# A change to a kernel

A Trainium2 kernel in raw Bass. Each change is traced through the code before it is run; then its result is given, and at the end why.

## The inputs

From the reference program:

~~~python
D_MODEL = 1024
BATCH = 1
SEQ = 256
DEPTH = 2
CTX_LEN = 256
GRID_W = 64
N_MIXERS = 2
N_HEADS = 8
HEAD_DIM = 64
V_DIM = 2 * HEAD_DIM
QK_WIDTH = N_HEADS * 2 * HEAD_DIM
V_WIDTH = N_HEADS * V_DIM
ROPE_THETA = 10000.0
ROPE_PAIRS = HEAD_DIM // 4
N_FOURIER_GROUPS = 4
FOURIER_GROUP = D_MODEL // N_FOURIER_GROUPS
D_FF = 2816
N_MOD = 9
Q_BLOCK = 128
EPS = 1e-6
N_ATTN_LAYERS = (DEPTH + N_MIXERS - 1) // N_MIXERS
N_FOURIER_LAYERS = DEPTH // N_MIXERS
DEPTH_2 = 1
CHUNK = 64
SB_BLOCK = 128
SB_HEADS = 8
SB_HEAD_DIM = 64
SB_WIDTH = SB_HEADS * SB_HEAD_DIM
RET_HEADS = 8
RET_QK_DIM = 64
RET_V_DIM = 128
RET_QK_WIDTH = RET_HEADS * RET_QK_DIM
RET_V_WIDTH = RET_HEADS * RET_V_DIM
IN_COLS = 3 * SB_WIDTH + 2 * RET_QK_WIDTH + 2 * RET_V_WIDTH
N_BRANCHES = 2
ROPE_BASE = 10000.0
N_GROUPS = 4
EXPERTS_PER_GROUP = 4
N_EXPERTS = N_GROUPS * EXPERTS_PER_GROUP
TOP_K_IN_GROUP = 2
D_FF_EXPERT = 512
_drawn_inputs = setup_inputs
def setup_inputs(seed=0):
    out = dict(first_inputs(seed))
    for name, value in second_inputs(seed + 1).items():
        if name != "x":
            out[name + "_2"] = value
    return out
def setup_inputs(seed=0):
    import zlib
    import numpy as np
    out = dict(_drawn_inputs(seed))
    spreads = {}
    factors = {'attn_q_g': 3.68,
     'attn_k_g': 4.026,
     'attn_lam_q1': 3.816,
     'attn_lam_k1': 5.071,
     'attn_lam_q2': 3.929,
     'attn_lam_k2': 8.0,
     'norm_mix_g_2': 2.679,
     'b_gate_2': 6.304,
     'ret_norm_g_2': 5.062,
     'norm_ffn_g_2': 3.184,
     'b_group_router_2': 4.149,
     'b_expert_router_2': 4.061,
     'norm_final_g_2': 2.841}
    for name, (base, spread) in spreads.items():
        noise = np.random.default_rng([zlib.crc32(name.encode()), seed]).standard_normal(out[name].shape)
        drawn = base * np.exp(spread * noise) if base else spread * noise
        out[name] = __import__('jax').numpy.asarray(drawn.astype(out[name].dtype))
    for name, factor in factors.items():
        out[name] = (out[name] * factor).astype(out[name].dtype)
    return out
~~~

## The kernel

This version passes the check below. Parts that the changes do not touch are left out, as marked.

~~~python
from contextlib import ExitStack
import numpy as np
import concourse.bass as bass
from concourse import mybir
F32 = mybir.dt.float32
F32R = mybir.dt.float32r
ALU = mybir.AluOpType
ACT = mybir.ActivationFunctionType
AX_X = mybir.AxisListType.X
P = 128
D = 1024
KD = D // P
SEQ = 256
# ... lines 14 to 19 left out
U = 4
HEADS = 8
# ... lines 22 to 26 left out
MOD_FIRST = 3 * D // MOD_W
# ... lines 28 to 46 left out
FOURIER_GROUPS = 4
# ... lines 48 to 65 left out
PAIR_DOWN = 2 * DOWN_SLABS
PAIRS = N_EXPERTS // 2
SMALL = 4
ROOT_MEAN = 1.0 / 32
assert ROOT_MEAN ** 2 * D == 1.0
MIX = 5
QUART = 6
QUARTER = P // 4
HALF = P // 2
MIX_FROM = 2 * P + HALF
XG_SLOTS = 4 * P
# ... lines 77 to 83 stand in the diff
TILES = 4
TILE = P // TILES
K_BATCHES = HEADS // TILES
K_SPREAD_BANK = ((5, 2, 3, 6), (7, 2, 3, 6))
EARLY_UNITS = 10
UNITS = 2 * HEADS
TURN_BANK = (6, 7, 4, 5)
Z_AT = (1, 9, 17, 26)
SOFT_AT = (2, 10, 19, 27)
SUM_AT = (5, 13, 22, 30)
# ... lines 94 to 100 stand in the diff
RG_AT = 44
RET_SUM_AT = 43
ROOT_AT = 43
SPREAD_AT = (45, 47)
RET_SCALE = {45: (0, 1), 46: (2, 3), 47: (4, 5), 48: (6, 7)}
RET_GATE_AT = 45
HEAD_BATCHES = HEADS // TILES
HEAD_PAIRS = HEADS // 2
RET_BESIDE = 6
DECAY_AT = RET_AT - 2 + 2 * U
DEC_W = SEQ + P
# ... lines 112 to 119 left out
CONST = {}
_at = 0
for _name, _n in (("ident", P), ("ones", P), ("row_sums", 2 * ROW_BATCH), ("quad_sums", ROW_TILES * ROW_BATCH), ("one_row", 44), ("first", 4), ("blk64", P), ("after", P),
                  ("half_sums", K_BATCHES * TILE), ("head_sums", HEAD_BATCHES * TILE), ("keep", DEC_W), ("cosA", SEQ), ("sinA", SEQ), ("cosB", SEQ), ("sinB", SEQ)):
# ... lines 124 to 137 left out
def make_constants():
# ... lines 139 to 151 left out
    before = (i[:, None] < i[None, :]).astype(np.float32)
# ... lines 153 to 169 left out
    put("cosA", np.cos(ang.astype(np.float64)))
    put("sinA", np.where((i % 64 < 32)[:, None], -1.0, 1.0) * np.sin(ang.astype(np.float64)))
    freq32 = (np.float32(10000.0) ** (-(np.arange(32, dtype=np.float32)) / 32)).astype(np.float32)
    ang = (t[None, :].astype(np.float32) * freq32[i % 32][:, None]).astype(np.float32)
    put("cosB", np.cos(ang.astype(np.float64)))
    put("sinB", np.where((i % 64 < 32)[:, None], -1.0, 1.0) * np.sin(ang.astype(np.float64)))
# ... lines 176 to 183 left out
    dft_d = np.concatenate([np.cos(a), np.sin(a), np.cos(angles(n, np.array([P]))), np.zeros((256, 1))], 1) / 16
    a = angles(n, np.arange(SPEC_W))
    dft_n = np.concatenate([np.cos(a), -np.sin(a)], 1) / 16
# ... lines 187 to 217 left out
def stream():
    def ffn(name):
        for t, size in enumerate(THIRDS):
# ... lines 221 to 233 left out
    yield "rq", 1, KD
    yield "sbv", 1, KD
    yield "rk", 1, KD
# ... lines 237 to 242 left out
def build(nc, t, out):
    ph = phases()
    names = [s[0] for s in stream()]
    def next_nk(name):
        i = names.index(name) + 1
        return ph[names[i]][2] if i < len(names) else 0
    with ExitStack() as ctx:
# ... lines 250 to 319 left out
        x_rstd = [sb(f"x_rstd{i}", 4 * BOTH, at=at) for i, at in enumerate((region, region + 4 * KD * BOTH))]
# ... lines 321 to 328 left out
        A = At(region)
        QKW = SEQ + BOTH
        qk = A("qk", HEADS * QKW)
# ... lines 332 to 335 left out
        k_turned = sb("k_turned", TILES * SEQ, at=rv_at)
# ... lines 337 to 346 left out
        tq = A("tq", QKW)
        tr = A("tr", QKW)
# ... lines 349 to 353 left out
        A = At(region)
# ... lines 355 to 361 left out
        A = At(region)
# ... lines 363 to 365 left out
        rq = A("rq", 4 * SEQ)
        rk = A("rk", 4 * SEQ)
# ... lines 368 to 378 left out
        A = At(region)
# ... lines 380 to 402 left out
        assert CONST["cosA"][0] + KD * P == N_CONST
        xg_mix = sb("xg_mix", KD * P, at=cst_at + 4 * CONST["cosA"][0])
        raw_more = sb("raw_more", U * SLOT, at=nhi_at)
        ps = ctx.enter_context(nc.psum_tensor("ps", [P, 8 * 512], F32))
        def bank(b, n=512, first=0, parts=slice(0, P)):
            return ps[parts, 512 * b + first:512 * b + first + n]
        rope_table = cst[:, CONST["cosA"][0]:CONST["cosA"][0] + 2 * SEQ]
# ... lines 410 to 414 left out
        evacuated = sem("evacuated")
# ... lines 416 to 439 left out
        head_shifted = in_x
        def times_shifted(n):
            return 32 + 16 * TILES * (n // TILES + 1)
        ret_shifted = in_x[0:2]
        def times_ret_shifted(j):
            return times_shifted(2 * HEADS - 1) + 2 * 16 * TILES * (j // 2 + 1)
        x_squared = sem("x_squared")
        in_vec = sem("in_vec")
        in_const = sem("in_const")
# ... lines 449 to 468 left out
        def tn(name, n=0):
            if name not in TINY:
                TINY[name] = (sum(w for _, w in TINY.values()), n)
# ... lines 472 to 526 left out
        split_no = {i: q for q, i in enumerate(SPLIT)}
# ... lines 528 to 570 left out
        def y_sent(b, n):
            return 2 * Y_ORDER.index(b) + n + 1
# ... lines 573 to 576 left out
        def const(name, cols_=None):
            at, n = CONST[name]
            return cst[:, at:at + (n if cols_ is None else cols_)]
# ... lines 580 to 604 left out
        def value_bank(n):
            return {UNITS - 4: 1, UNITS - 3: 4, UNITS - 2: 5}.get(n, 2)
# ... lines 607 to 610 left out
        def root_rows(h):
            return qk[:, h * QKW + SEQ:h * QKW + 2 * SEQ]
# ... lines 613 to 615 left out
        def q_pair(h):
            slot = (h + 2) % Q_RING
            return q_pairs[:, slot * 2 * SEQ:(slot + 1) * 2 * SEQ]
# ... lines 619 to 623 left out
        def turned_ret(j, i):
            return nt[:, (2 * (j % 2) + i) * SEQ:(2 * (j % 2) + i + 1) * SEQ]
        def tile_sums(h):
            return const("head_sums")[:, TILE * (h // TILES):TILE * (h // TILES + 1)]
# ... lines 628 to 676 left out
        def turned_tokens(x, g):
            at = g * BOTH + H_COLS.start
            return x[0:P - 1, at + SEQ:at:-1]
        def shift_column(rest):
            return nhi[:, :].rearrange("p (k n) -> p k n", k=KD)[:, :, BOTH + rest:BOTH + rest + 1]
        def shift_of(c, s):
            at = 72 * c + 24 * s
            return modc[:, at:at + KD].unsqueeze(2)
        S = {}
        def stage_sem(name):
            if name not in S:
# ... lines 688 to 694 stand in the diff
                     "rot_done", "z_done", "sp_done", "lk_done", "suf_done",
                     "arg_done", "w_exp", "sbo_done", "sb_hi", "sb_lo",
                     "rs_done", "rw_done", "ro_done", "ro_spread", "ro_sq", "ro_ss", "ro_var", "ro_rstd", "ro_full", "ro_hi", "ro_lo",
                     "gate_raw", "gate_done", "mix_full", "mix_hi", "mix_lo",
                     "xt_turned", "xt_sq", "xt_hi", "xt_lo", "rt_ps", "rt_max", "rt_onehot", "rt_counts",
                     "rt_order", "rt_place", "rt_exp", "rt_e2", "rt_weights", "ws_ps", "ws_ready", "sm_ps", "sm_done",
                     "g_ps", "g_hi", "g_lo", "m_silu", "m_hidden", "m_turned", "mh_hi_done", "mh_lo_done",
                     "yo_hi", "yo_lo", "sc_done", "x_added", "ys_added", "fin_out"):
            stage_sem(name)
        def vector_rows():
            pairs = []
# ... lines 706 to 708 left out
                              ("ret_norm", t["ret_norm_g_2"]), ("b_gate", t["b_gate_2"])):
                n = src.shape[0] * src.shape[1] // P
                pairs.append((vrow[VEC[name]:VEC[name] + n, 0:P], src.rearrange("a (k p) -> (a k) p", p=P)))
            for half in range(2):
                for name, src in (("q_g", t["attn_q_g"]), ("k_g", t["attn_k_g"])):
                    pairs.append((vrow[VEC[name]:VEC[name] + 1, 64 * half:64 * half + 64], src))
            pairs.append((vrow[VEC["sub_g"]:VEC["sub_g"] + 1, 0:P], t["attn_sub_g"]))
            for l in range(2):
                pairs.append((vrow[0:72, (1 + l) * P:(2 + l) * P], t["b_mod"][l, :].rearrange("(k p) -> k p", p=P)))
            return pairs
        beside0 = ph["rq"][0]
# ... lines 720 to 725 stand in the diff
                sp.dma_start(dst.rearrange("p (k n) -> p k n", k=KD), k128(t["w_mod"][l])[:, :, bass.ds(m * MOD_W, MOD_W)]).then_inc(landed_, 16)
            def slab(r, u, nk, src, first=False):
                if not first:
                    sp.wait_ge(lo_ready, U * (r - 1) + u + 1)
                sp.dma_start(raw[:, u * SLOT:u * SLOT + nk * P].rearrange("p (k n) -> p k n", k=nk), src).then_inc(landed[u], 16)
            def cols_of(w, c):
                return k128(w)[:, :, bass.ds(c * P, P)]
            def first_slab(u):
                slab(0, u, KD, cols_of(t["ffn1_w_gu"][0], u // 2 + (D_FF // P if u % 2 else 0)), first=True)
            def first_unit(m):
                mod_unit(0, UNIT_ORDER[m], mod_early[m][:, :], slot_landed[m])
            for i, src in enumerate((t["ctx"], t["x"])):
# ... lines 738 to 751 left out
            def shift_ret(j):
                sp.wait_ge(evacuated, U * ph["rk"][0] + j + 1)
                if j >= 2:
                    sp.wait_ge(S["rot_done"], 2 * (j - 1))
                for i, x in enumerate((rq, rk)):
                    shift(turned_ret(j, i), x[:, j * SEQ:(j + 1) * SEQ], ret_shifted[j % 2])
            def shifts_ret(name):
                def before(c):
                    T = beside_at(name) + c
                    if T in RET_SHIFT_AT:
                        shift_ret(RET_SHIFT_AT.index(T))
# ... lines 763 to 800 left out
            def late_units(js):
                for j in js:
# ... lines 803 to 806 left out
                    l, m, dst, landed_, _ = row_unit(MOD_FIRST + j)
                    mod_unit(l, m, dst[:, :], landed_)
            def ffn(name, w_gu, w_d, mods=False, ahead=None):
                at = 0
                for th, size in enumerate(THIRDS):
                    if ahead:
                        ahead(th)
                    r0, rounds, _ = ph[f"{name}.up{th}"]
# ... lines 815 to 830 left out
                    r0, rounds, _ = ph[f"{name}.down{th}"]
                    for i in range(rounds):
                        for u in range(U):
                            c = U * i + u
                            if mods and th == len(THIRDS) - 1:
                                late_units({KD - 2: (0, 1), KD - 1: (2, 3)}.get(c, ()))
# ... lines 837 to 841 left out
            def plain(name, w, c0, nk=KD, after=None, before=None):
                r0, rounds, _ = ph[name]
                for i in range(rounds):
                    for u in range(U):
                        c = c0 + U * i + u
                        if before:
                            before(U * i + u)
                        slab(r0 + i, u, nk, k128(w)[:, :, c * P:(c + 1) * P])
                        if after:
                            after(U * i + u)
            w = t["attn_w_qkv"][0]
            def late_loads(c):
                late_units({1: (4,), 2: (5,), 3: (6, 7)}.get(c, ()))
                if c == 3:
                    sp.wait_ge(mod_summed, QUADS)
                    sp.dma_start(cst[:, N_CONST_FIRST:N_CONST], t["consts"][:, N_CONST_FIRST:]).then_inc(in_const, 16)
                    sp.dma_start(head_rows[:, :], t["head_rows"]).then_inc(in_const, 16)
            def shift_k(h):
                sp.wait_ge(evacuated, U * ph["k"][0] + h + 1)
                if h >= TILES:
                    sp.wait_ge(S["qk_roped"], h - TILES + 1)
                g = h % TILES
# ... lines 864 to 869 stand in the diff
            plain("q", w, 0, before=shift_k)
            sp.wait_ge(evacuated, 4 * ph["k"][0])
            sp.wait_ge(mod_first_done, len(BATCH_BANK))
            for i, name in enumerate(("attn_lam_q1", "attn_lam_k1", "attn_lam_q2", "attn_lam_k2")):
                sp.dma_start(lamv[:, 64 * i:64 * i + 64], t[name][0:1, :].to_broadcast([P, 64])).then_inc(S["in_lam"], 16)
            sp.dma_start(half_rows[:, :], t["half_rows"]).then_inc(S["in_lam"], 16)
            plain("v", w, 2 * KD, before=shift_q)
            plain("wo", t["attn_w_o"][0], 0)
            def waves(th):
                if th == 1:
                    sp.wait_ge(evacuated, 4 * ph["l0f2.up0"][0])
# ... lines 881 to 889 left out
            for name, c0 in (("sbq", 0), ("sbk", 4), ("rq", 12), ("sbv", 8), ("rk", 16), ("rv", 20)):
# ... lines 891 to 930 left out
            def up_load(t_, c, b):
                w = expert_rows(t["w_exp_gate_2"] if c < 4 else t["w_exp_up_2"], t_, b)
                if t_ == b == 0 and c < 2:
                    for j, half_landed in enumerate((slot_landed[c], landed[0] if c else S["in_dft"])):
# ... lines 935 to 966 left out
        @block.scalar
        def _(act):
            link_at = [0]
            def link(ins):
                link_at[0] += 1
                ins.then_inc(act_link, 1)
                act.wait_ge(act_link, link_at[0])
# ... lines 974 to 978 left out
            def plain(name, side=None, squares=None, mods=None, late=None, ahead=None):
                r0, rounds, nk = ph[name]
                def body(i, last):
                    for u in range(U):
                        if mods is not None:
                            if i == u == 0:
                                mod_scale(r0 - mods, 0, r0 - mods)
                            if U * i + u + 1 < U * rounds:
                                mod_scale(r0 - mods + i + (u + 1) // U, (u + 1) % U, r0 - mods + i)
                        if squares and i == 0 and u == 0:
                            nc.scalar.activation(rootc[:, :], epsc[:, :], ACT.Sqrt)
                        n_k = next_nk(name) if last else nk
                        final = squares and last and u == U - 1
                        if ahead:
                            ahead(U * i + u)
                        if n_k and not final:
                            split_hi(i + (r0 + 1), u, n_k)
                        if squares:
                            square(squares[0], squares[1], U * i + u, U * (r0 + i) + u + 1)
                        if late:
                            late_hi(late, U * i + u)
                        if n_k and final:
                            split_hi(i + (r0 + 1), u, n_k)
                        if side:
                            side(U * i + u)
                if side or ahead or squares or mods is not None:
                    for i in range(rounds):
                        body(i, i == rounds - 1)
                else:
                    run(act, rounds, body)
# ... lines 1009 to 1053 left out
            def ffn(name, T, squares=None, mods=False, late=None, norm=None):
                for th, size in enumerate(THIRDS):
# ... lines 1056 to 1104 left out
            def norm_hi(s, T, shift, between=None):
                for k in range(KD):
# ... lines 1107 to 1109 left out
                    for j, (b, at) in enumerate(zip(shift(k), (T - SEQ, 0))):
# ... lines 1111 to 1119 left out
            act.dma_start(cst[:, 0:N_CONST_FIRST], t["consts"][:, 0:N_CONST_FIRST]).then_inc(in_const, 16)
            for dst, src in vector_rows():
                act.dma_start(dst, src).then_inc(in_vec, 16)
            for i, junk in enumerate((sq, nt, sg, hf)):
# ... lines 1124 to 1133 left out
            def first_hi(k):
                if k in BATCH_FIRST:
                    act.wait_ge(first_gain, BATCH_FIRST.index(k) + 1)
# ... lines 1137 to 1165 left out
            def k_square(h):
                act.wait_ge(S["k_copied"], h + 1)
# ... lines 1168 to 1171 left out
            def q_square(h):
# ... lines 1173 to 1176 left out
                if 2 <= h < Q_RING:
                    act.wait_ge(S["qk_roped"], 2 * (h + 1))
                if h >= Q_RING:
                    act.wait_ge(S["qk_roped"], HEADS + h - Q_RING + 1)
                nc.scalar.activation(q_pair(h)[:, 0:SEQ], bank(h % U, SEQ), ACT.Copy, scale=col("q_g")).then_inc(evacuated, 1)
            def k_root():
                act.wait_ge(S["qk_var"], 2)
                nc.scalar.activation(tq[:, 0:BOTH], tr[:, 0:BOTH], ACT.Sqrt).then_inc(S["qk_rstd"], 1)
            def q_root():
                act.wait_ge(S["qk_var"], 4)
                nc.scalar.activation(tq[:, BOTH:BOTH + 4 * HEADS], tr[:, BOTH:BOTH + 4 * HEADS], ACT.Sqrt, scale=1.0 / 64).then_inc(S["qk_rstd"], 1)
# ... lines 1188 to 1205 left out
            act.wait_ge(S["qk_rstd"], 2)
            def exps(n):
                act.wait_ge(S["max_done"], n + 1)
                if n >= 2:
                    act.wait_ge(S["at_done"], n - 1)
                for c in range(2):
                    ti = 2 * (n % 2) + c
                    nc.scalar.activation(ee[:, ti * BOTH:(ti + 1) * BOTH], bank(4 + ti), ACT.Exp, bias=mx[:, ti:ti + 1],
                                         scale=q_scale(n)[:, c:c + 1], accum_out=rsum[:, ti:ti + 1]).then_inc(S["exp_done"], 1)
# ... lines 1215 to 1221 left out
            def o_square(n):
                act.wait_ge(S["o_copied"], n + 1)
                h, q = n // 2, n % 2
                nc.scalar.activation(qk[:, h * QKW + q * P:h * QKW + (q + 1) * P], unit_tokens(n), ACT.Square, accum_out=tr[:, n:n + 1]).then_inc(S["on_sq"], 1)
# ... lines 1226 to 1295 left out
            def beside(T):
# ... lines 1297 to 1300 left out
                for c in range(4):
                    if T == Z_AT[c]:
# ... lines 1303 to 1307 left out
                        nc.scalar.activation(wk(0), wk(1), ACT.Ln, bias=const("ones", 1)).then_inc(S["sp_done"], 1)
# ... lines 1309 to 1311 left out
                for p in range(HEAD_PAIRS):
# ... lines 1313 to 1336 left out
            for name in ("rq", "sbv", "rk", "rv", "gates", "sbout", "rg"):
# ... lines 1338 to 1377 left out
            def hidden_hi(t_, blocks):
                for b in blocks:
                    act.wait_ge(S["m_turned"], blocks_before(t_) + turn_order(t_).index(b) + 1)
                    turned = turned_of(b).rearrange("p (q n) -> p q n", q=4) if b == QUART else turned_of(b)
                    nc.scalar.activation(mh_of(0, t_, b), turned, ACT.Copy).then_inc(S["mh_hi_done"], 1)
# ... lines 1383 to 1461 left out
        @block.vector
        def _(dve):
            link_at = [0]
            def link(ins):
                link_at[0] += 1
                ins.then_inc(dve_link, 1)
                dve.wait_ge(dve_link, link_at[0])
# ... lines 1469 to 1483 left out
            def plain(name, evac, mods=None, side=None, squares=None, late=None, first=None):
                r0, rounds, nk = ph[name]
                def body(i, last):
                    for u in range(U):
                        if mods is not None:
                            mod_job(i + r0 - mods, u)
                        dve.wait_ge(slab_done, U * i + (U * r0 + u + 1))
                        evac(u, U * i + u)
                        if late and U * i + u:
                            late_lo(late, U * i + u - 1)
                        if squares and U * i + u >= 2:
                            add_square(squares[0], squares[1], U * i + u - 1)
                        if first:
                            first(U * i + u)
                        n_k = next_nk(name) if last else nk
                        if n_k and not (squares and last and u == U - 1):
                            split_lo(i + (r0 + 1), u, n_k)
                        if side:
                            side(U * i + u)
                if mods is not None or side or squares or first:
                    for i in range(rounds):
                        body(i, i == rounds - 1)
                else:
                    run(dve, rounds, body)
# ... lines 1508 to 1518 left out
            def late_split(name):
                r0, rounds, _ = ph[name]
# ... lines 1521 to 1585 left out
            def finish_lo(s, k):
                gain, _ = fin_columns(s, k)
# ... lines 1588 to 1590 left out
            def hidden_pair_late(r, p, h, late_h, j, split0, split1, scaled, gated):
                x2 = nt[:, p * BOTH:(p + 1) * BOTH]
                f = hf[:, p * BOTH:p * BOTH + SEQ]
                pair = ps[:, 2 * p * 512:2 * (p + 1) * 512].rearrange("p (b n) -> p b n", b=2)
                dve.wait_ge(slab_done, U * r + 2 * p + 2)
                v.reduce_sum(bcol[:, 2 * p:2 * p + 2], pair[:, :, SEQ:SEQ + SHIFT_COLS], AX_X)
                v.tensor_tensor(x2.rearrange("p (b n) -> p b n", b=2), pair[:, :, 0:SEQ], rstd[:, 0:SEQ].unsqueeze(1).to_broadcast([P, 2, SEQ]),
# ... lines 1598 to 1612 left out
            def ffn(name, T, gate, squares, mods=False, late=None, norm=None):
                for th, size in enumerate(THIRDS):
# ... lines 1615 to 1667 left out
            def add_to_x(T, gate):
                def evac(u, c):
                    g = gate(c)
                    for i, (col_, at) in enumerate(zip(g, (T - SEQ, 0))):
# ... lines 1672 to 1682 left out
            def norm_apply(s, T, gain, shift, root):
                def lo_of(k):
                    for j, (b, at) in enumerate(zip(shift(k), (T - SEQ, 0))):
# ... lines 1686 to 1719 left out
            def take_mod(sets, l, b0, b1, last=True):
                for i, (k, cond) in enumerate(sets):
# ... lines 1722 to 1727 left out
            def gain_cols(sets, l, s, signal=None):
                for i, (k, _) in enumerate(sets):
# ... lines 1730 to 1738 left out
            def gate_cols(sets, s):
                for k, _ in sets:
# ... lines 1741 to 1758 left out
            for i in range(4):
                v.tensor_scalar(sqsum[:, i * P:(i + 1) * P], const("ident"), rstd[:, i:i + 1], None, ALU.mult).then_inc(x_made, 1)
# ... lines 1761 to 1831 left out
                dve.wait_ge(mod_copied, 5)
                gate_cols(XC, 0)
                link(v.memset(rstd[:, :], 0.0))
            ffn("l0f1", BOTH, gates_of((0, 1), 0), 1, mods=True)
            norm_var(1, P)
            dve.wait_ge(x_products, 11)
            norm_apply(1, BOTH, mod_gain((0, 1), 1), mod_shift((0, 1), 1), bank(4))
            late_split("l0f1.down2")
            def keep(dst_of, width):
                def evac(u, c):
                    v.tensor_copy(dst_of(c), bank(u, width)).then_inc(evacuated, 1)
# ... lines 1843 to 1863 stand in the diff
            for s in range(3):
                gain_cols(((2, 0),), 1, s)
                gate_cols(((2, 0),), s)
            def k_inverse():
                dve.wait_ge(S["qk_summed"], K_BATCHES)
                v.tensor_scalar(tq[:, 0:BOTH], bank(5), 1.0 / 64, EPS, ALU.mult, ALU.add).then_inc(S["qk_var"], 1)
                dve.wait_ge(S["qk_var"], 1)
                v.reciprocal(tr[:, 0:BOTH], tq[:, 0:BOTH]).then_inc(S["qk_var"], 1)
            def q_inverse():
                x = slice(BOTH, BOTH + 4 * HEADS)
                dve.wait_ge(S["qk_summed"], K_BATCHES + HEADS)
# ... lines 1875 to 1891 stand in the diff
                dve.wait_ge(S["qk_ss"], h + 1)
                dve.wait_ge(S["qk_roped"], h + 1)
                v.tensor_tensor(keys, keys, bank(b), ALU.mult).then_inc(S["qk_done"], 1)
# ... lines 1895 to 1907 stand in the diff
                split_lo(ph["v"][0] + c // 2 + 1, 2 * (c % 2) + u, KD)
            def lambdas():
                dve.wait_ge(S["lam"], 2)
                link(v.tensor_tensor(lams[:, 4:5], lams[:, 3:4], lams[:, 2:3], ALU.subtract))
                link(v.tensor_scalar(lams[:, 5:6], lams[:, 4:5], -LAM_INIT, None, ALU.add))
                link(v.tensor_scalar(gqk[:, 0:1], col("sub_g"), 1.0 - LAM_INIT, None, ALU.mult))
            def rows_max(n):
                dve.wait_ge(S["s_done"], n + 1)
                if n >= 2:
                    dve.wait_ge(S["exp_done"], 2 * n - 2)
                b = score_bank(n)
                link(v.reduce_max(unit_cols(gqk4, n), ps[:, 512 * b:512 * (b + 2)].rearrange("p (c n) -> p c n", c=2), AX_X))
                v.scalar_tensor_tensor(out=unit_cols(mx, n), in0=unit_cols(gqk4, n), scalar=-1.0, in1=q_scale(n), op0=ALU.mult, op1=ALU.mult).then_inc(S["max_done"], 1)
            def weights(n):
                q = n % 2
                dve.wait_ge(S["exp_done"], 2 * n + 2)
# ... lines 1924 to 1937 left out
            def o_diag(h):
                dve.wait_ge(S["on_rstd"], 1 if 2 * h < EARLY_UNITS else 2)
                v.tensor_tensor(root_rows(h).rearrange("p (q n) -> p q n", q=2), const("ident").unsqueeze(1).to_broadcast([P, 2, P]),
# ... lines 1941 to 1946 left out
            dve.wait_ge(S["qk_rstd"], 2)
# ... lines 1948 to 2046 left out
            keep2 = const("keep").unsqueeze(1).to_broadcast([P, 2, DEC_W])
            def beside(T):
                for c in range(4):
                    if T == SBO_LO_AT[c]:
                        dve.wait_ge(S["sb_hi"], c + 1)
                        v.tensor_tensor(chunk(nlo, c, part=X_COLS), bank(6, SEQ), chunk(nhi, c, part=X_COLS).bitcast(F32), ALU.subtract).then_inc(S["sb_lo"], 1)
                for c in range(4):
                    if T == SOFT_AT[c]:
                        dve.wait_ge(S["sp_done"], c + 1)
                        link(v.tensor_scalar(wk3(2), two(4), 0.125, None, ALU.mult))
                        link(v.scalar_tensor_tensor(out=wk(3), in0=wk(2), scalar=0.0, in1=wk(0), op0=ALU.max, op1=ALU.add))
                        v.tensor_tensor(wk3(4), wk3(3), keep2, ALU.mult).then_inc(S["lk_done"], 1)
                        link(v.tensor_tensor(wk(2), wk(2), wk(3), ALU.subtract))
                    if T == SUM_AT[c]:
                        dve.wait_ge(S["suf_done"], c + 1)
                        v.tensor_tensor(wk3(1), wk3(2), two(6), ALU.subtract).then_inc(S["arg_done"], 1)
# ... lines 2063 to 2077 stand in the diff
                        v.tensor_copy(yr[:, 2 * p * SEQ:2 * (p + 1) * SEQ], bank(6 + p % 2)).then_inc(S["ro_full"], 1)
                    if T == RET_AT + 2 * p:
                        dve.wait_ge(S["rs_done"], p + 1)
                        dve.wait_ge(S[f"in_dec{p % 2}"], 16 * (p // 2 + 1))
                        if p >= 2:
                            dve.wait_ge(S["ro_done"], p - 1)
                        v.scalar_tensor_tensor(out=wk3(p % 2), in0=two(4), scalar=0.125, in1=pair_decay(p).rearrange("p (a n) -> p a n", a=2),
                                               op0=ALU.mult, op1=ALU.mult).then_inc(S["rw_done"], 1)
                if T == ROOT_AT:
                    dve.wait_ge(S["ro_ss"], 1)
                    v.tensor_scalar(nt[:, 0:SEQ], bank(6, SEQ), 1.0 / P, EPS, ALU.mult, ALU.add).then_inc(S["ro_var"], 1)
                    dve.wait_ge(S["ro_var"], 1)
                    v.reciprocal(rv_[:, 0:SEQ], nt[:, 0:SEQ]).then_inc(S["ro_var"], 1)
                for h in RET_SCALE.get(T, ()):
# ... lines 2092 to 2120 left out
            plain("rq", scaled_chunks_of(rq), side=beside_phase("rq"))
            rows_pairs("sbv", rows_of(sbv, 512), side=rows_side("sbv"))
            plain("rk", chunks_of(rk), side=beside_phase("rk"))
# ... lines 2124 to 2178 left out
            first4 = const("first").unsqueeze(1).to_broadcast([P, 4, 4])
# ... lines 2180 to 2213 left out
            v.scalar_tensor_tensor(out=key, in0=counts, scalar=8.0, in1=const("first"), op0=ALU.mult, op1=ALU.add)
# ... lines 2215 to 2355 left out
            def hidden(t_, blocks, used):
                dve.wait_ge(moe_used, used)
                for b in blocks:
# ... lines 2359 to 2362 left out
                    dve.wait_ge(S["m_silu"], blocks_before(t_) + silu_order(t_).index(b) + 1)
                    j = 5 * b + turn_of(t_, int(b in (SMALL, QUART)))
                    v.scalar_tensor_tensor(out=hf_of(b), in0=up_of(b), scalar=wslot[:, j:j + 1], in1=sg_of(b), op0=ALU.mult, op1=ALU.mult).then_inc(S["m_hidden"], 1)
            def hidden_lo(t_, blocks):
                for b in blocks:
                    if b in (SMALL, MIX, QUART):
                        continue
                    dve.wait_ge(S["mh_hi_done"], blocks_before(t_) + turn_order(t_).index(b) + 1)
# ... lines 2371 to 2442 left out
        @block.tensor
        def _(pe):
# ... lines 2445 to 2456 left out
            def slab(r, u, nk, T, xh, xl, part, first=False, wide_chunk=None):
# ... lines 2458 to 2460 left out
                for j, k in enumerate([*range(k0, nk), *range(k0)]):
# ... lines 2462 to 2480 left out
            def rows_pairs(name, T, side=None):
                r0, rounds, _ = ph[name]
# ... lines 2483 to 2519 left out
            def plain(name, T=SEQ, xh=nhi, xl=nlo, part=None, squares=None, chunk_ready=None, side=None, first=0, wide=None, hi_chunk=None):
                r0, rounds, nk = ph[name]
                def body(i, first=False):
                    for u in range(U):
                        if chunk_ready and first and u < 2:
                            if u == 0 and hi_chunk:
                                first_pair_high(r0, nk, T, xh, xl, part or tok(T), hi_chunk, chunk_ready)
                            elif u == 0:
                                first_pair(r0, nk, T, xh, xl, part or tok(T), chunk_ready)
                        else:
                            slab(i + r0, u, nk, T, xh, xl, part or tok(T), wide_chunk=wide.get(U * i + u) if wide else None)
                        if side:
                            side(U * i + u)
                if side:
                    for i in range(rounds):
                        body(i, i == 0)
                elif chunk_ready:
                    body(0, True)
                    rounds_of(1, rounds, body)
                else:
                    rounds_of(first, rounds, body)
                if squares:
                    norm_sum(*squares)
            def unit_rows(m):
# ... lines 2544 to 2546 left out
                _, _, w, landed_, at = row_unit(m)
# ... lines 2548 to 2557 left out
            def job_rows(r):
# ... lines 2559 to 2563 left out
                for j in range(ROW_TILES):
                    slot = r % 2 * U + j
                    ins = pe.matmul(bank(BATCH_BANK[batch], MOD_W, 0, slice(32 * j, 32 * j + 32)), const("one_row")[:, ROW_BATCH - 1 - q:ROW_BATCH + 31 - q],
                                    macc[:, slot * MOD_W:(slot + 1) * MOD_W], start=(q == 0), stop=last)
                ins.then_inc(mod_summed, 1)
            def turn(batch):
                pe.wait_ge(mod_rows_copied, batch + 1)
                copied = {1: 1, 2: 2, 3: 3, 4: 4, 5: 5, 7: 7}.get(batch)
# ... lines 2572 to 2574 left out
                for b in range(2):
                    if not rows:
                        l, m, _, _, _ = row_unit(batch_units(batch)[0])
# ... lines 2578 to 2585 left out
                    ins = pe.matmul(o, row_buffer(batch)[:, b * P:(b + 1) * P], const("quad_sums" if rows else "row_sums", n), start=True, stop=True)
# ... lines 2587 to 2597 left out
            def ffn(name, T, norm, mods=False, squares=None):
# ... lines 2599 to 2601 left out
                for th, size in enumerate(THIRDS):
# ... lines 2603 to 2637 left out
            def norm_sum(s, T):
                pe.wait_ge(sq_used, (KD - 1) * s)
                pe.matmul(bank(4, T), const("ones"), sqsum[:, 0:T], start=True, stop=False)
                pe.wait_ge(sq_ready, KD * s)
                last = (KD - 1) % 2 * BOTH
                pe.matmul(bank(4, T), const("ones"), sq[:, last:last + T], start=False, stop=True).then_inc(sq_summed, 1)
# ... lines 2644 to 2651 left out
            pe.wait_ge(in_const, 16)
            for i in range(8):
# ... lines 2654 to 2658 left out
                for k in range(4):
                    at = tc * D + (4 * half + k) * P
                    ins = pe.transpose(bank(i % 4, P, k * P), xraw[:, at:at + P], const("ident"))
                ins.then_inc(x_products, 1)
            pe.wait_ge(in_vec, 16 * N_VEC_DMAS)
            pe.transpose(bank(6, N_VEC), vrow[0:N_VEC, 0:P], const("ident")[0:N_VEC, 0:N_VEC])
            for l in range(2):
                ins = pe.transpose(bank(6, 72, N_VEC + 72 * l), vrow[0:72, (1 + l) * P:(2 + l) * P], const("ident")[0:72, 0:72])
            ins.then_inc(x_products, 1)
            for i in range(4):
                pe.wait_ge(x_made, 8 + i + 1)
                ins = pe.matmul(bank(4, P, i * P), const("ones"), sqsum[:, i * P:(i + 1) * P], start=True, stop=True)
# ... lines 2671 to 2682 left out
            def idle_products(n):
                for _ in range(n):
                    pe.matmul(bank(3), const("ident"), chunk(xs, 0), start=True, stop=True)
# ... lines 2686 to 2732 left out
            def token_sums_of(x, start, stop):
                for g in range(TILES):
                    ins = pe.matmul(bank(4, P, 0, tile_of(g)), const("ones")[:, 0:TILE], x[:, g * P:(g + 1) * P], start=start, stop=stop)
# ... lines 2736 to 2745 left out
            pe.matmul(bank(4), const("ones"), rstd[:, :], start=True, stop=True).then_inc(x_products, 1)
            turn(LATE_ROWS)
            unit_rows(MOD_FIRST + ROW_BATCH)
            def k_sums(b):
                pe.wait_ge(evacuated, U * ph["k"][0] + TILES * (b + 1))
                w = const("half_sums")[:, b * TILE:(b + 1) * TILE]
# ... lines 2752 to 2754 left out
            def q_sums(h):
                pe.wait_ge(evacuated, U * ph["q"][0] + h + 1)
                g = h % TILES
                for q in range(2):
                    ins = pe.matmul(bank(4, 2, 2 * HEADS * q + 2 * h), k_sq[:, g * BOTH + q * P:g * BOTH + (q + 1) * P], const("half_sums")[:, 0:2], start=True, stop=True)
                ins.then_inc(S["qk_summed"], 1)
            def k_side(c):
                if c == 1:
                    turn(LATE_ROWS + 1)
                if c == TILES:
                    pe.wait_ge(in_const, 48)
                    k_sums(0)
# ... lines 2767 to 2772 left out
            plain("k", BOTH, wide_hi, wide_lo, chunk_ready=k_chunk, side=k_side, hi_chunk=k_chunk_hi)
# ... lines 2774 to 2779 left out
            def k_spread(b):
                if b == 0:
                    pe.wait_ge(evacuated, U * ph["v"][0])
                    pe.wait_ge(S["in_lam"], 80)
                    pe.wait_ge(S["qk_rstd"], 1)
                else:
                    pe.wait_ge(S["qk_done"], TILES)
                for g in range(TILES):
                    part = slice(g * TILE, (g + 1) * TILE)
                    pe.matmul(bank(K_SPREAD_BANK[b][g], BOTH), half_rows[part, b * P:(b + 1) * P], tq[part, 0:BOTH], start=True, stop=True).then_inc(S["qk_ss"], 1)
# ... lines 2790 to 2806 left out
                if part and b == 1:
                    ins.then_inc(S["v_done"], 1)
                if part and b == 3:
                    ins.then_inc(slab_done, 2)
            for i in range(V_FIRST - 1):
                value_half(i)
                if i == 0:
                    q_sums(HEADS - 1)
                if i % 2:
                    k_spread(i // 2)
            def scores(n):
                h, q = n // 2, n % 2
# ... lines 2819 to 2824 stand in the diff
                    s = slice(64 * c, 64 * c + 64)
                    ins = pe.matmul(bank(score_bank(n) + c), qk[s, h * QKW + q * P:h * QKW + (q + 1) * P], qk[s, h * QKW + SEQ:(h + 1) * QKW],
                                    start=True, stop=True)
                ins.then_inc(S["s_done"], 1)
            def turn(n):
                q = n % 2
                pe.wait_ge(S["a_done"], n + 1)
                if n == UNITS - 2:
                    pe.wait_ge(evacuated, U * v0 + U * 2)
                elif n:
                    pe.wait_ge(S["at_copied"], n if n < UNITS - 1 else n - 1)
                for kc in range(4):
                    ins = pe.transpose(bank(weight_bank(n), P, kc * P), ee[:, 2 * q * BOTH + kc * P:2 * q * BOTH + (kc + 1) * P], const("ident"))
# ... lines 2838 to 2912 left out
            def token_sums():
                pe.wait_ge(sq_ready, KD * FOURIER_NORM)
                pe.wait_ge(sq_used, (KD - 1) * FOURIER_NORM)
                for tc in range(2):
                    o, last = bank(4, 1, 510 + tc), (KD - 1) % 2 * BOTH + tc * P
                    pe.matmul(o, sqsum[:, tc * P:(tc + 1) * P], const("ones", 1), start=True, stop=False)
                    ins = pe.matmul(o, sq[:, last:last + P], const("ones", 1), start=False, stop=True)
# ... lines 2920 to 2957 left out
            def f_chunk(k):
                if k == FOURIER_GROUPS:
                    pe.wait_ge(S["in_dft"], 48)
                g, turned = k % FOURIER_GROUPS, k // FOURIER_GROUPS
                pe.wait_ge(S["f_hi"], 2 * g + 1 + turned)
                pe.wait_ge(S["f_lo"], FOURIER_GROUPS + 2 * g + 1 + turned)
# ... lines 2964 to 2971 left out
            def beside(T):
                for c in range(4):
                    if T == SBO_AT[c]:
                        pe.wait_ge(S["lk_done"], 2 * c + 2)
                        if c == 0:
                            pe.wait_ge(evacuated, U * ph["rk"][0])
# ... lines 2978 to 2984 left out
                for c in range(4):
                    if T == Z_AT[c]:
                        if c == 0:
                            pe.wait_ge(evacuated, U * ph["rq"][0])
# ... lines 2989 to 2993 left out
                    if T == SUM_AT[c]:
# ... lines 2995 to 2997 left out
                        for j in range(2):
                            m = wk(4)[:, j * DEC_W:(j + 1) * DEC_W]
                            pe.matmul(bank(6 + j, SEQ), const("after"), m[:, 0:SEQ], start=True, stop=False)
                            pe.matmul(bank(6 + j, P, P), const("ones"), m[:, SEQ:DEC_W], start=False, stop=True)
                            ins = pe.matmul(bank(6 + j, P, SEQ), const("after"), m[:, SEQ:DEC_W], start=True, stop=True)
                        ins.then_inc(S["suf_done"], 1)
                for p in range(HEAD_PAIRS):
# ... lines 3005 to 3016 left out
                    if T == RET_AT + 2 * p:
                        if p == 0:
                            pe.wait_ge(S["rot_done"], 8)
                        else:
                            pe.wait_ge(S["rw_done"], p)
                        for j in range(2):
                            ins = pair_scores(4 + j, rk, rq, j, p)
                        ins.then_inc(S["rs_done"], 1)
                if T == RET_SUM_AT:
                    pe.wait_ge(S["ro_sq"], HEAD_PAIRS)
# ... lines 3027 to 3042 left out
            plain("rq", part=X_COLS, side=beside_phase("rq"), wide={2: 0})
            pe.wait_ge(nlo_ready, splits_before(7) + KD)
            rows_pairs("sbv", SEQ, side=rows_side("sbv"))
            plain("rk", part=normal, side=beside_phase("rk"), wide={0: 4, 2: 4})
# ... lines 3047 to 3052 left out
            def chunk_rows(k):
# ... lines 3054 to 3060 left out
                for h in range(2):
                    ins = pe.transpose(turned_pair(q)[:, k % 2, h], x[:, h * P:(h + 1) * P], const("ident"))
# ... lines 3063 to 3071 left out
            def idle(n, b):
                for _ in range(n):
                    pe.matmul(bank(b, SEQ), const("ident"), chunk(xs, 0, part=X_COLS), start=True, stop=True)
# ... lines 3075 to 3077 left out
            before, ones = const("keep", P), const("ones")
# ... lines 3079 to 3083 left out
            def gather(k, first):
# ... lines 3085 to 3092 left out
                for j, u in enumerate((uhi, ulo)):
# ... lines 3094 to 3097 left out
            def turn_places():
                pe.wait_ge(S["rt_place"], 4)
                pe.wait_ge(S["g_lo"], KD - 1)
                for b in range(5):
                    for h in range(2):
                        ins = pe.transpose(ps[:, 4 * 512 + b * SEQ + h * P:4 * 512 + b * SEQ + (h + 1) * P], pmat[:, h * SLOTS + b * P:h * SLOTS + (b + 1) * P].bitcast(F32), const("ident"))
# ... lines 3104 to 3112 left out
            def up_slab(t_, c, b_):
# ... lines 3114 to 3120 left out
                def high_pair(b, j):
                    o, xh, xl, w, first, _ = operands(b, j)
                    pe.matmul(o, xh, h_[:, w], start=first, stop=False)
                    pe.matmul(o, xl, h_[:, w], start=False, stop=False)
                def low_product(b, j):
                    o, xh, _, w, _, last = operands(b, j)
# ... lines 3127 to 3144 left out
                for b in blocks_in(t_, b_):
                    if 2 <= t_ < IN_GROUP + 2 and c == 0 and GATE_BANK[b] == Y_BANK[SMALL]:
                        pe.wait_ge(S["ys_added"], t_ - 1)
                    if c == 4 and b == 1:
                        pe.wait_ge(S["m_silu"], blocks_before(t_) + silu_order(t_).index(0) + 1)
# ... lines 3150 to 3152 left out
            def up_small(t_, c):
                i = up_index(t_, c, 1)
                w = slab_whole(i)
                if c == 4:
                    pe.wait_ge(S["m_silu"], blocks_before(t_) + silu_order(t_).index(SMALL) + 1)
# ... lines 3158 to 3209 left out
            def up_quarter(c):
                i = up_index(QUARTERED, c, 1)
                w = slab_whole(i)
                if c == 4:
                    pe.wait_ge(S["m_silu"], blocks_before(QUARTERED) + silu_order(QUARTERED).index(QUART) + 1)
# ... lines 3215 to 3228 left out
            def turn_hidden(t_, blocks):
                for b in blocks:
                    pe.wait_ge(S["m_hidden"], blocks_before(t_) + turn_order(t_).index(b) + 1)
                    for j in range({SMALL: 2, QUART: 1}.get(b, 4)):
                        ins = pe.transpose(turned_of(b)[:, j * P:(j + 1) * P], hf_of(b)[:, j * P:(j + 1) * P], const("ident"))
# ... lines 3234 to 3362 left out
~~~

## The check

Each version is built for the chip and then run in the instruction-level simulator with its race detector on. The run must end, and the outputs must be finite and agree with the reference within bounds. A version can fail by a data race, a semaphore race, a deadlock, NaN or inf, wrong values, a read of memory that it has not written, or a refusal by the build. The simulator fills memory that was never written with NaN and refuses most reads of bytes that still belong to an earlier tile.

## Change 1, to the kernel above

~~~diff
--- before.py
+++ after.py
@@ -77,7 +77,6 @@
 HALF_BLOCKS = 4 * 4 * 2
 V_FIRST = 6
 Q_RING = 4
-K_ROPE_AT = {3: (0,), 4: (1, 2), 5: (3, 4), 6: (5,), 7: (6,)}
 V_LATER = (2,) * 12 + (1, 1, 0, 0)
 KEEP_AT = {1: (0, 1), 3: (1, 0), 5: (1, 1), 7: (2, 0), 9: (2, 1), 11: (3, 0), 13: (3, 1)}
 V_SPLIT_AT = {1: (0, 0), 2: (0, 1), 5: (1, 0), 6: (1, 1), 9: (2, 0), 10: (2, 1), 14: (3, 0), 15: (3, 1)}
@@ -94,7 +93,6 @@
 WEIGHT_AT = (7, 15, 23, 31)
 SBO_AT = (9, 17, 25, 33)
 SBO_LO_AT = (10, 19, 26, 34)
-ROT_AT = (13, 15, 22, 24)
 RET_SHIFT_AT = (17, 18, 22, 24)
 RET_AT = 34
 GATE_AT = 32
@@ -688,7 +686,7 @@
                 S[name] = sem(name)
             return S[name]
         for name in ("lo_ahead", "in_lam", "v_done", "qk_summed", "in_dft", "in_dec0", "in_dec1", "ro_scaled", "in_router", "router_scaled",
-                     "k_copied", "qk_roped", "qk_ss", "qk_var", "qk_rstd", "qk_done", "s_done", "max_done", "exp_done",
+                     "k_copied", "rope_step", "qk_roped", "qk_ss", "qk_var", "qk_rstd", "qk_done", "s_done", "max_done", "exp_done",
                      "a_done", "at_done", "at_copied", "o_done", "o_copied", "lam",
                      "on_sq", "on_var", "on_rstd", "on_diag", "on_turned", "on_hi", "on_lo",
                      "xf_ready", "y_done", "y_copied", "f_done", "f_hi", "f_lo",
@@ -720,6 +718,33 @@
         def beside_at(name):
             return U * (ph[name][0] - beside0)
         block = ctx.enter_context(nc.Block())
+        @block.gpsimd
+        def _(pool):
+            g = nc.gpsimd
+            steps = [0]
+            def step(ins):
+                steps[0] += 1
+                ins.then_inc(S["rope_step"], 1)
+                pool.wait_ge(S["rope_step"], steps[0])
+            def rope_in_place(x, turned, sin, cos, done):
+                step(g.tensor_tensor(turned, turned, sin, ALU.mult))
+                step(g.tensor_tensor(x, x, cos, ALU.mult))
+                g.tensor_tensor(x, x, turned, ALU.add).then_inc(done, 1)
+            pool.wait_ge(in_const, 48)
+            for h in range(HEADS):
+                pool.wait_ge(evacuated, U * ph["k"][0] + h + 1)
+                pool.wait_ge(head_shifted[h % TILES], times_shifted(h))
+                rope_in_place(qk[:, h * QKW + 2 * SEQ:(h + 1) * QKW], k_turned[:, (h % TILES) * SEQ:(h % TILES + 1) * SEQ],
+                              const("sinA"), const("cosA"), S["qk_roped"])
+            for h in range(HEADS):
+                pair = q_pair(h)
+                pool.wait_ge(head_shifted[(HEADS + h) % TILES], times_shifted(HEADS + h))
+                step(g.tensor_tensor(pair, pair, rope_table, ALU.mult))
+                g.tensor_tensor(qk[:, h * QKW:h * QKW + SEQ], pair[:, 0:SEQ], pair[:, SEQ:2 * SEQ], ALU.add).then_inc(S["qk_roped"], 1)
+            for j in range(HEAD_PAIRS):
+                pool.wait_ge(ret_shifted[j % 2], times_ret_shifted(j))
+                for i, x in enumerate((rq, rk)):
+                    rope_in_place(x[:, j * SEQ:(j + 1) * SEQ], turned_ret(j, i), const("sinB"), const("cosB"), S["rot_done"])
         @block.sync
         def _(sp):
             def mod_unit(l, m, dst, landed_):
@@ -864,6 +889,7 @@
                 shift(k_turned[:, g * SEQ:(g + 1) * SEQ], qk[:, h * QKW + 2 * SEQ:(h + 1) * QKW], head_shifted[g])
             def shift_q(h):
                 sp.wait_ge(evacuated, U * ph["q"][0] + h + 1)
+                sp.wait_ge(S["qk_roped"], HEADS + h - TILES + 1)
                 pair = q_pair(h)
                 shift(pair[:, SEQ:2 * SEQ], pair[:, 0:SEQ], head_shifted[(HEADS + h) % TILES])
             plain("k", w, KD, after=late_loads)
@@ -1843,21 +1869,7 @@
                 return evac
             def keep_k(u, h):
                 v.tensor_scalar(qk[:, h * QKW + SEQ:(h + 1) * QKW], bank(u), col("k_g"), None, ALU.mult).then_inc(S["k_copied"], 1)
-            def k_rope(h):
-                kx = qk[:, h * QKW + 2 * SEQ:(h + 1) * QKW]
-                g = h % TILES
-                turned = k_turned[:, g * SEQ:(g + 1) * SEQ]
-                dve.wait_ge(evacuated, U * ph["k"][0] + h + 1)
-                dve.wait_ge(head_shifted[g], times_shifted(h))
-                v.tensor_tensor(turned, turned, const("sinA"), ALU.mult)
-                link(v.tensor_tensor(kx, kx, const("cosA"), ALU.mult))
-                v.tensor_tensor(kx, kx, turned, ALU.add).then_inc(S["qk_roped"], 1)
-            def k_side(c):
-                if c == TILES - 1:
-                    dve.wait_ge(in_const, 48)
-                for h in K_ROPE_AT.get(c, ()):
-                    k_rope(h)
-            plain("k", keep_k, side=k_side)
+            plain("k", keep_k)
             dve.wait_ge(mod_first_done, len(BATCH_BANK))
             take_mod(((2, 0),), 1, 0, 72)
             dve.wait_ge(mod_copied, 8)
@@ -1875,17 +1887,9 @@
                 v.tensor_scalar(tq[:, x], bank(4, 4 * HEADS), 1.0 / 64, EPS, ALU.mult, ALU.add).then_inc(S["qk_var"], 1)
                 dve.wait_ge(S["qk_var"], 3)
                 v.reciprocal(tr[:, x], tq[:, x]).then_inc(S["qk_var"], 1)
-            def q_rope(h):
-                pair = q_pair(h)
-                dve.wait_ge(head_shifted[(HEADS + h) % TILES], times_shifted(HEADS + h))
-                link(v.tensor_tensor(pair, pair, rope_table, ALU.mult))
-                v.tensor_tensor(qk[:, h * QKW:h * QKW + SEQ], pair[:, 0:SEQ], pair[:, SEQ:2 * SEQ], ALU.add).then_inc(S["qk_roped"], 1)
             def q_side(c):
                 if c == 0:
                     k_inverse()
-                    k_rope(HEADS - 1)
-                else:
-                    q_rope(c - 1)
             def k_head(h):
                 keys = qk[:, h * QKW + SEQ:(h + 1) * QKW]
                 b = K_SPREAD_BANK[h // TILES][h % TILES]
@@ -1895,13 +1899,11 @@
             plain("q", lambda u, c: None, side=lambda c: q_side(c) if c < HEADS - 1 else None)
             for h in range(TILES):
                 k_head(h)
-            q_rope(HEADS - 2)
             q_inverse()
             dve.wait_ge(S["in_lam"], 80)
             lam2 = lamv[:, :].rearrange("p (a b n) -> p a b n", a=2, b=2)
             link(v.tensor_tensor(lamt[:, :].rearrange("p (a n) -> p a n", a=2), lam2[:, :, 0, :], lam2[:, :, 1, :], ALU.mult))
             v.reduce_sum(lams[:, 0:2], lamt[:, :].rearrange("p (a n) -> p a n", a=2), AX_X).then_inc(S["lam"], 1)
-            q_rope(HEADS - 1)
             k_head(TILES)
             k_head(HEADS - 1)
             def split_after(c, u):
@@ -2063,15 +2065,6 @@
                     if T == WEIGHT_AT[c]:
                         dve.wait_ge(S["w_exp"], c + 1)
                         v.tensor_tensor(wk3(3), wk3(0), keep2, ALU.mult).then_inc(S["lk_done"], 1)
-                if T in ROT_AT:
-                    j = ROT_AT.index(T)
-                    for i, x in enumerate((rq, rk)):
-                        x, turned = x[:, j * SEQ:(j + 1) * SEQ], turned_ret(j, i)
-                        if i == 0:
-                            dve.wait_ge(ret_shifted[j % 2], times_ret_shifted(j))
-                        v.tensor_tensor(turned, turned, const("sinB"), ALU.mult)
-                        link(v.tensor_tensor(x, x, const("cosB"), ALU.mult))
-                        v.tensor_tensor(x, x, turned, ALU.add).then_inc(S["rot_done"], 1)
                 for p in range(HEAD_PAIRS):
                     if T == RET_AT + 2 * p + 1:
                         dve.wait_ge(S["ro_done"], p + 1)
@@ -2819,6 +2812,7 @@
                 if n == 0:
                     pe.wait_ge(S["qk_var"], 3)
                 pe.wait_ge(S["qk_done"], (TILES, TILES + 2)[n] if n < 2 else HEADS)
+                pe.wait_ge(S["qk_roped"], HEADS + h + 1)
                 if n >= 2:
                     pe.wait_ge(S["exp_done"], 2 * n - 2)
                 for c in range(2):
~~~

### Trace

1. Inventory, in diff order.
- `K_ROPE_AT` and `ROT_AT` go.
- The semaphore name `rope_step` is added.
- A new gpsimd block takes all three rope families: k (`qk` columns 2*SEQ..3*SEQ, `k_turned`), q (`q_pairs`, `qk` columns 0..SEQ), and ret (`rq`, `rk`, `nt` slots). It signals `qk_roped` and `rot_done`.
- `shift_q` gains a wait on `qk_roped`.
- The Vector side loses `k_rope`, its `in_const` wait, the `q_rope` calls and the ROT_AT block.
- `scores` gains `pe.wait_ge(S["qk_roped"], HEADS + h + 1)`.

2. Names and legality. The block uses `q_pair`, `turned_ret`, `times_shifted`, `times_ret_shifted` and `rope_table`, all defined above it. `rope_step` is in the list that `stage_sem` walks. `g.tensor_tensor` mult and add touch only SBUF, so the ban on PSUM for GpSimd is not met. The operands are the tensors and dtypes that Vector used. Shapes: `pair` is 512 columns and `rope_table` is 2*SEQ = 512. Legal.

3. Does one Pool instruction read what the previous one has not finished? In `rope_in_place` the multiplies go through `step`, each followed by `pool.wait_ge(S["rope_step"], steps[0])`. The final add reads both products after those waits. The Trainium skill's GPSIMD page says Pool instructions in a row are no barrier between cores; here each dependent pair has a wait, and every operand keeps its own partitions. The final add has no wait, but the next head touches other columns: another `qk` head and another `k_turned` slot, or another ring slot. Counts for `rope_step`: 16 for k, 8 more for q, 16 for ret, 40 in all, with only Pool incrementing. The steps hold.

4. K ropes, first trip. h=0 waits `evacuated` at k0*4+1 and `head_shifted[0]` >= 32+64 = 96. `shift_k(4)` uses the same semaphore but first waits `qk_roped` >= 1, so it cannot fill the count that Pool is waiting for. h=4 waits >= 160. The next user of semaphore 0 is `shift_q(0)`. Could it advance the semaphore before Pool passes 160? The new line `sp.wait_ge(S["qk_roped"], HEADS + h - TILES + 1)` gives 5 for h=0, which is k head 4 done. h=3 gives 8, k head 7. h=4 gives 9, q head 0. h=7 gives 12, q head 3. Each is exactly the previous user of that semaphore, so that added line answers the question.

5. Q ring reuse. ACT writes `q_pair(h)[:, 0:SEQ]`. For h=4 the slot is 2, last used by h=0, and the wait is HEADS+0+1 = 9. For h=7 it is 12, head 3. For h=2 (slot 0) the wait is 6 and for h=3 (slot 1) it is 8, which fits k heads 4,5 and 6,7 if `q_pairs` starts at `k_turned`; the declaration is left out. Pool increments k 0..7 and then q 0..7 in that order, as Vector did, so every threshold keeps its meaning.

6. Do Pool's q operands have an order behind ACT and the DMA? `shift_q` waits `evacuated` for q head h, then sends its DMAs; Pool waits for their full count. ACT's write comes before the DMA, so both halves are ordered. q has no direct `evacuated` wait on Pool, but it is not needed through that chain.

7. Keys. `k_head(h)` multiplies `qk` columns SEQ..3*SEQ in place, including the roped part. Its printed `dve.wait_ge(S["qk_roped"], h + 1)` stays, and is now a true cross-engine wait. The products read the result after `qk_done`. Sound.

8. Query rows. Formerly `qk_done` implied some q ropes through Vector order; now it does not. `scores(0)` waits 9, scores(1) 9, a middle one n=6 (h=3) waits 12, and n=15 waits 16. The operand `qk[s, h*QKW + q*P ...]` is head h only. Later `o_square` overwrites those columns after its unit's scores. That removed ordering is replaced.

9. Is the removed `dve.wait_ge(in_const, 48)` missed? Pool waits 48 itself before `sinA`. Vector later reads `keep`, possibly in the second constant load. PE waits `in_const` 48 at c == TILES, then issues `k_sums`, and `k_inverse` waits `qk_summed` K_BATCHES. Vector is behind the load before those readers.

10. Deadlock. `shift_q(7)` waits q head 3 roped, which needs `shift_q(3)`, earlier on the SP queue, and Pool. Apart from its own `rope_step`, Pool waits only for `evacuated`, the constants and shifts. ACT for q head 7 needs q head 3 roped; SP reaches `shift_q(3)` before v slab 3, whose predecessors need `lo_ready` from Vector's q-phase splits. Those splits no longer sit behind `q_rope`, so Vector is freer than before. `k_head(3)` needs `qk_roped` 4, long past. PE at n=14 needs `shift_q(7)`, which precedes v slab 7; the slabs ahead of it need splits from round v0, made in plain("q"). No cycle appears.

11. Retention. `shift_ret(0)` waits `evacuated` U*rk0+1; `rq` is evacuated earlier by Vector. Pool waits `ret_shifted[0]` >= 288+128 = 416 for j=0 and 544 for j=2. `shift_ret(2)` waits `rot_done` 2, j=3 waits 4: both of Pool's adds for the earlier slot. Eight increments in all, and PE waits `rot_done` 8 before `pair_scores`. The k, q and ret use of in_x[0] is separated, since Pool finished q head 4 at 288 before `scores(8)` and all that follows.

12. Buffers reused after Pool. `nt[:, 0:SEQ]` is written by Vector at T=43, behind `ro_ss`, which follows `rs_done` and so `rot_done` 8. `xg_mix` lies over cosA..sinB, later still, and is behind the same wait. The region overlay of `rq` on `qk` follows all scores, hence `qk_roped` 16.

13. Does some writer of the `q_pairs` bytes, or of `nt` between T=24 and T=34, rely on Vector's former order? Formerly units n >= 2 were behind all q ropes through `qk_done` 8; now only heads up to h are. A buffer laid over `q_pairs` and written by exps or the weight copies would expose this. Most of the declarations (lines 332 to 346 and 349 to 367) are left out, so this stays open, with no printed line showing such an overlap.

14. Weighing. Values are the same arithmetic in fp32, and each printed hand-off has its wait. The riskiest new access is PE reading Pool's query rows, closed by the wait on HEADS + h + 1; next is the shared `head_shifted` count, closed by the new wait in `shift_q`. The residual danger is a data race through an unseen alias. The forecast is that the version passes.

Verdict before the run: it passes the check (chance of passing: 77 in 100).

### Result

The version passed the check. It also gave the right result on a Trainium2 chip.

## Why change 1 passed

A near version failed with a semaphore race:

~~~text
SemaphoreRace: SP (I-758) increments semaphore 123:slot_landed8 from 160 to 176 and is not ordered after Pool (I-201)'s wait for it >= 160, which can be met by SP (I-720) (incremented it to 112), SP (I-721) (incremented it to 128), SP (I-722) (incremented it to 144), SP (I-723) (incremented it to 160) and also by SP (I-721) (incremented it to 128), SP (I-722) (incremented it to 144), SP (I-723) (incremented it to 160) and this update: on hardware the wait may pass after either.
~~~

From that version to this one:

~~~diff
--- before.py
+++ after.py
@@ -890,4 +890,5 @@
             def shift_q(h):
                 sp.wait_ge(evacuated, U * ph["q"][0] + h + 1)
+                sp.wait_ge(S["qk_roped"], HEADS + h - TILES + 1)
                 pair = q_pair(h)
                 shift(pair[:, SEQ:2 * SEQ], pair[:, 0:SEQ], head_shifted[(HEADS + h) % TILES])
~~~

The weak point is the count shared between k and q shifts. For k heads 4 to 7 Pool waits `times_shifted(h)`, 32 + 64 * 2 = 160. `shift_q(h - 4)` adds to the same semaphore, its first DMA taking it from 160 to 176. In `shift_q` the new wait on `HEADS + h - TILES + 1` is 5 to 8 for h = 0 to 3: the k head that last used the semaphore is already roped, so Pool is past its wait. For h = 4 to 7 it is 9 to 12, the earlier q head.

The near version lacked only that line. Its message shows SP (I-758) going from 160 to 176, unordered against Pool (I-201)'s wait for 160, which I-720 to I-723 should meet. The pair is likely k head 4 and `shift_q(0)`; the message names no head.

In the kernel before the change Vector's order did this work. `split_lo` at k's c = 7 came after `k_rope(4)`, and SP's last q slab waited `lo_ready` for it before `shift_q(0)`. Pool took the ropes out of that chain, and for q heads 0 and 1 `evacuated` says nothing about Pool: ACT waits for `qk_roped` only from head 2 on.

The rule is in the message, and the DMA skill page agrees: in-flight DMAs sharing a semaphore can satisfy a wait before the first has landed. The near version on a chip: not run.

The trace in hindsight. Step 4 decided it: it asked whether `shift_q(0)` could advance the count before Pool passed 160, and closed that with the values 5, 8, 9 and 12, the case that the near version's message shows. Step 8 correctly closed the query rows through `HEADS + h + 1`.

Step 5 rested on an "if" about where `q_pairs` starts, and step 12 on the left-out link from `ro_ss` back to `rs_done`. Step 13 left open an overlay of `q_pairs` or `nt`; the pass shows the checker found no such race, and the correct chip run alone would not exclude one.

To carry over. When work moves to another engine, recount every semaphore that it waits on and that is used again by later DMAs: the issuer of the next increments must be held behind the moved wait or behind the increments that this wait counts, since the old engine's order no longer does it.
